# A change to a kernel

A Trainium2 kernel in Tile for eight cores. Each change is traced through the code before it is run; then its result is given, and at the end why.

## The inputs

From the reference program:

~~~python
D_MODEL = 2048
BATCH = 1
SEQ = 512
DEPTH = 1
D_MIX = D_MODEL
D_FOURIER = D_MIX // 2
N_FOURIER_GROUPS = 4
FOURIER_GROUP = D_FOURIER // N_FOURIER_GROUPS
D_MLSTM = D_MIX - D_FOURIER
N_MLSTM_HEADS = 4
HEAD_V = D_MLSTM // N_MLSTM_HEADS
HEAD_QK = HEAD_V // 2
D_QK = N_MLSTM_HEADS * HEAD_QK
N_GATES = 4 * N_MLSTM_HEADS
D_IN = D_FOURIER + 2 * D_QK + 2 * D_MLSTM + N_GATES
CHUNK = 64
D_FF = 5632
CONV_W = 3
N_MOD = 6
EPS = 1e-6
M_INIT = -1e30
kernel_name = "hybrid_fnet_mlstm_convffn_adaln_block"
_drawn_inputs = setup_float32
def setup_float32(seed: int = 0) -> dict:
    key = jax.random.key(0)
    ks = jax.random.split(key, 20)
    f32 = jnp.float32
    H = N_MLSTM_HEADS
    x = jax.random.normal(ks[0], (BATCH, SEQ, D_MODEL), f32)
    c = jax.random.normal(ks[1], (BATCH, D_MODEL), f32)
    w_ada = jax.random.normal(ks[2], (D_MODEL, N_MOD * D_MODEL), f32) * (0.5 * D_MODEL ** -0.5)
    b_ada = 0.02 * jax.random.normal(ks[3], (N_MOD * D_MODEL,), f32)
    norm1_w = 1.0 + 0.02 * jax.random.normal(ks[4], (D_MODEL,), f32)
    w_in = jax.random.normal(ks[5], (D_MODEL, D_IN), f32) * (D_MODEL ** -0.5)
    bi_f = -1.0 + 0.1 * jax.random.normal(ks[6], (H,), f32)
    bf_f = jnp.linspace(3.0, 6.0, H, dtype=f32) + 0.1 * jax.random.normal(ks[7], (H,), f32)
    bi_b = -1.0 + 0.1 * jax.random.normal(ks[8], (H,), f32)
    bf_b = jnp.linspace(3.0, 6.0, H, dtype=f32) + 0.1 * jax.random.normal(ks[9], (H,), f32)
    b_gates = jnp.concatenate([bi_f, bf_f, bi_b, bf_b])
    mlstm_norm_w = 1.0 + 0.02 * jax.random.normal(ks[10], (D_MLSTM,), f32)
    w_out = jax.random.normal(ks[11], (D_MIX, D_MODEL), f32) * (D_MIX ** -0.5)
    norm2_w = 1.0 + 0.02 * jax.random.normal(ks[12], (D_MODEL,), f32)
    w_up = jax.random.normal(ks[13], (D_MODEL, 2 * D_FF), f32) * (D_MODEL ** -0.5)
    w_conv = jax.random.normal(ks[14], (CONV_W, 2 * D_FF), f32) * (CONV_W ** -0.5)
    b_conv = 0.02 * jax.random.normal(ks[15], (2 * D_FF,), f32)
    w_down = jax.random.normal(ks[16], (D_FF, D_MODEL), f32) * (D_FF ** -0.5)
    norm_f_w = 1.0 + 0.02 * jax.random.normal(ks[17], (D_MODEL,), f32)
    return {"x": x, "c": c, "w_ada": w_ada, "b_ada": b_ada, "norm1_w": norm1_w,
            "w_in": w_in, "b_gates": b_gates, "mlstm_norm_w": mlstm_norm_w, "w_out": w_out,
            "norm2_w": norm2_w, "w_up": w_up, "w_conv": w_conv, "b_conv": b_conv,
            "w_down": w_down, "norm_f_w": norm_f_w}
def setup_float32(seed=0):
    import zlib
    import numpy as np
    out = dict(_drawn_inputs(seed))
    spreads = {}
    factors = {'norm1_w': 8.0, 'mlstm_norm_w': 27.951, 'norm2_w': 8.0, 'b_conv': 8.0, 'norm_f_w': 8.182}
    for name, (base, spread) in spreads.items():
        noise = np.random.default_rng([zlib.crc32(name.encode()), seed]).standard_normal(out[name].shape)
        drawn = base * np.exp(spread * noise) if base else spread * noise
        out[name] = __import__('jax').numpy.asarray(drawn.astype(out[name].dtype))
    for name, factor in factors.items():
        out[name] = (out[name] * factor).astype(out[name].dtype)
    return out
def setup_inputs():
    return {k: jnp.asarray(v).astype(jnp.bfloat16) for k, v in setup_float32(0).items()}
~~~

## The kernel

This version passes the check below. Parts that the changes do not touch are left out, as marked.

~~~python
import ml_dtypes
import numpy as np
import concourse.bass as bass
from concourse import mybir
BF = mybir.dt.bfloat16
F32 = mybir.dt.float32
ALU = mybir.AluOpType
ACT = mybir.ActivationFunctionType
GROUPS = [list(range(8))]
AXES = ("core_a", "core_b", "hbm")
EPS = 1e-6
P = 128
SEQ = 512
FF = 704
NCH = 11
def input_shard_spec():
    return {"w_out": (None, AXES), "w_down": (AXES, None)}
def _tables():
    t = np.arange(512)[:, None].astype(np.float64)
    s = np.arange(512)[None, :].astype(np.float64)
    ang = 2 * np.pi * ((t * s) % 512) / 512
    cs = np.concatenate([np.cos(ang)[:, 0:257], np.sin(ang)[:, 1:256]], axis=1)
# ... lines 23 to 38 left out
def kernel(tc, ins, outs):
# ... lines 40 to 42 left out
    d_bf = nc.inline_tensor(bft, "ktab_bf")
    d_f = nc.inline_tensor(f32t, "ktab_f")
    def allgather(dst, src, pat):
        with tc.collective(replica_groups=GROUPS, shared_outs=[dst], sems=1) as cc:
            (recv,) = cc.sems
            inc = cc.remote_dma_broadcast_einops(dst, src, remote_sem=recv, repeat=pat)
            cc.wait_inc(recv, inc, acquire=[dst])
# ... lines 50 to 52 left out
    def load(out_, in_, depth=3, after=None):
        if early_loads[0] > 0:
            early_loads[0] -= 1
            depth = max(depth, 4)
        i = nc.sync.dma_start(out=out_, in_=in_)
        if after is not None:
            tc.add_manual_dep(
                getattr(i, "ins", i),
                after.name,
                mybir.DependencyInfo(mybir.DependencyClass.Sync, mybir.DependencyReason.DATA),
                reason="keeps the queues free for the exchange",
            )
        if len(history) >= depth:
            tc.add_manual_dep(
                getattr(i, "ins", i),
                history[-depth].name,
                mybir.DependencyInfo(mybir.DependencyClass.Sync, mybir.DependencyReason.DATA),
                reason="bounded load queue",
            )
        history.append(getattr(i, "ins", i))
        if small:
            o, s_ = small.pop(0)
            nc.sync.dma_start(out=o, in_=s_)
    def alltoall(dst, src, pat="R P S F -> S P R F"):
        with tc.collective(replica_groups=GROUPS, shared_outs=[dst], sems=1) as cc:
            (recv,) = cc.sems
            inc = cc.remote_dma_broadcast_einops(dst, src, remote_sem=recv, rearrange=pat)
            cc.wait_inc(recv, inc, acquire=[dst])
    ET = mybir.EngineType
    with (
        tc.manual_schedule(engines={ET.PE, ET.SP, ET.Pool, ET.Activation, ET.DVE}),
        tc.sbuf_pool(name="keep", bufs=1) as kp,
        tc.psum_pool(name="pacc", bufs=4) as pacc,
        tc.psum_pool(name="ptp", bufs=2) as ptp,
        tc.psum_pool(name="psm", bufs=2) as psm,
    ):
        pidv = nc.vector.partition_id()
        pidg = nc.gpsimd.partition_id()
        identb = kp.tile([P, 128], BF, name="identb")
        cst = kp.tile([P, 4, 512], BF, name="cst")
        cgsg = kp.tile([P, 2, 2, 256], BF, name="cgsg")
        ftab = kp.tile([P, 5, 128], F32, name="ftab")
        identf, tri_le, tri_ge = ftab[:, 0, :], ftab[:, 1, :], ftab[:, 2, :]
        ones_f = kp.tile([P, 128], F32, name="ones_f")
        ones_b = kp.tile([P, 128], BF, name="ones_b")
        eps_t = kp.tile([P, 1], F32, name="eps_t")
# ... lines 99 to 101 left out
        eph = kp.tile([P, 1], F32, name="eph")
        nc.vector.memset(eph[:], 256 * EPS)
        rt1 = kp.tile([46, 128], BF, name="rt1")
        rt2 = kp.tile([64, 128], BF, name="rt2")
        vec1 = kp.tile([P, 46], F32, name="vec1")
        vec2 = kp.tile([P, 4, NCH], F32, name="vec2")
        bg = kp.tile([P, 16], BF, name="bg")
        nfw = kp.tile([P, 256], BF, name="nfw")
        mnw = kp.tile([P, 128], BF, name="mnw")
        modv = kp.tile([P, 12], F32, name="modv")
        sc = kp.tile([P, 16, 2], BF, name="sc")
        scf = kp.tile([P, 16], F32, name="scf")
        wout = kp.tile([P, 16, 256], BF, name="wout")
        wcs = kp.tile([P, 8, 2, 256], BF, name="wcs")
        wup = kp.tile([P, 16, 1472], BF, name="wup")
        xq = kp.tile([P, 2, 8, 260], F32, name="xq")
        xoT = kp.tile([P, 2, 512], BF, name="xoT")
# ... lines 119 to 125 left out
        ):
            ada_tiles = {}
            ada_src = ins["w_ada"].rearrange("(k p) c -> p k c", p=128)
            def load_ada(i, n=4, tile_=None):
                t = wap.tile([P, 16, 256], BF, name="wada") if tile_ is None else tile_
                s = 16 // n
                for q in range(n):
                    load(
                        t[:, s * q : s * q + s, :],
                        ada_src[:, s * q : s * q + s, bass.ds(pid * 256 + i * 2048, 256)],
                        depth=5 if i == 0 else 3,
                    )
                ada_tiles[i] = t
            def ada_add(i, ps):
                mo = modv[:, 2 * i : 2 * i + 2]
                nc.vector.tensor_add(mo, ps[:, :, 0], vec1[:, 16 + 2 * i : 18 + 2 * i])
                nc.vector.tensor_add(mo, mo, ps[:, :, 1])
            def ada_pieces(i):
                t = ada_tiles[i]
                ps = psm.tile([P, 2, 2], F32, name="sm")
                def gen():
                    for h in range(2):
                        for k in range(16):
                            nc.tensor.matmul(
                                ps[:, h, :], lhsT=t[:, k, h * 128 : h * 128 + 128], rhs=sc[:, k, :], start=(k == 0), stop=(k == 15)
                            )
                            yield
                return ps, gen()
            def calc_ada(i, add=True):
                t = ada_tiles[i]
                ps = psm.tile([P, 2, 2], F32, name="sm")
                for h in range(2):
                    for k in range(16):
                        nc.tensor.matmul(
                            ps[:, h, :],
                            lhsT=(t[k // 8][:, k % 8] if i == 5 else t[:, k])[:, h * 128 : h * 128 + 128],
                            rhs=sc[:, k, :],
                            start=(k == 0),
                            stop=(k == 15),
                        )
                if add:
                    ada_add(i, ps)
                return ps
            wg = p1.tile([P, 16, 16], BF, name="wg")
            wqk = p1.tile([P, 16, 128], BF, name="wqk")
            wuvo = p1.tile([P, 16, 384], BF, name="wuvo")
            xT = p1.tile([P, 16, 512], BF, name="xT")
            pb = p1.tile([P, 4, 384], BF, name="pb")
# ... lines 174 to 176 left out
            for i in range(4):
# ... lines 178 to 191 left out
                xt = px.tile([P, 2048], BF, name=f"xt{i}")
# ... lines 193 to 200 left out
            for q in range(2):
                load(wqk[:, 8 * q : 8 * q + 8, :], wsrc[:, 8 * q : 8 * q + 8, bass.ds(qbase, 128)])
            load(wg[:], wsrc[:, :, 4096:4112])
            for q in range(2):
                for b, c0 in enumerate((0, 2048, 3072)):
                    load(
                        wuvo[:, 8 * q : 8 * q + 8, b * 128 : b * 128 + 128],
                        wsrc[:, 8 * q : 8 * q + 8, bass.ds(pid * 128 + c0, 128)],
                    )
                if q == 1:
                    load(ftab[:], d_f[:, :].rearrange("p (a c) -> p a c", a=5))
            load(cst[:], d_bf[:, 128 : 128 + 2048].rearrange("p (a c) -> p a c", a=4))
            small.append((mnw[:], ins["mlstm_norm_w"][bass.ds(pid * 128, 128)].unsqueeze(0).to_broadcast([P, 128])))
            small.append((nfw[:], ins["norm_f_w"][bass.ds(pid * 256, 256)].unsqueeze(0).to_broadcast([P, 256])))
            for q in range(4):
                src = ins["b_conv"] if q == 0 else ins["w_conv"][q - 1]
                r0 = q * NCH
                small.append((rt2[r0 : r0 + 5, :], src[bass.ds(pid * FF, 640)].rearrange("(m p) -> m p", p=128)))
                small.append((rt2[r0 + 5 : r0 + 6, 0:64], src[bass.ds(pid * FF + 640, 64)].unsqueeze(0)))
                small.append((rt2[r0 + 5 : r0 + 6, 64:128], src[bass.ds(pid * FF + 5632 + 640, 64)].unsqueeze(0)))
                small.append(
                    (rt2[r0 + 6 : r0 + 11, :], src[bass.ds(pid * FF + 5632, 640)].rearrange("(m p) -> m p", p=128))
                )
            def load_wout():
                for q in range(4):
                    load(wout[:, 4 * q : 4 * q + 4, :], ins["w_out"].rearrange("(k p) c -> p k c", p=128)[:, 4 * q : 4 * q + 4, :])
                load(cgsg[:], d_bf[:, 2176 : 2176 + 1024].rearrange("p (a t c) -> p a t c", a=2, t=2))
            upsrc = ins["w_up"].rearrange("(k p) c -> p k c", p=128)
            def load_up(c0, c1, after=None, qs=range(4)):
                for q in qs:
                    for v in range(2):
                        load(
                            wup[:, 4 * q : 4 * q + 4, 768 * v + c0 : 768 * v + c1],
                            upsrc[:, 4 * q : 4 * q + 4, bass.ds(pid * FF + v * 5632 + c0, c1 - c0)],
                            after=after if q == qs[0] and v == 0 else None,
                        )
            junk = wcs[:, 0:4].rearrange("p a b c -> p (a b c)")
            rx = p1.tile([P, 4], F32, name="rx")
            g1 = p1.tile([P, 16], F32, name="g1")
            shl = p1.tile([P, 16, 2], BF, name="shl")
            wgf = p1.tile([P, 16, 16], F32, name="wgf")
            wg2 = p1.tile([P, 16, 32], BF, name="wg2")
            def x_tile(i):
                xt = xts[i]
                nc.scalar.activation(junk, xt[:], ACT.Square, accum_out=rx[:, i : i + 1])
                for hf in range(2):
                    tp = ptp.tile([P, 8, 128], BF, name="tp")
                    for k in range(8):
                        kk = hf * 8 + k
                        nc.tensor.transpose(tp[:, k, :], xt[:, kk * 128 : kk * 128 + 128], identb[:])
                    nc.vector.tensor_copy(xT[:, hf * 8 : hf * 8 + 8, i * 128 : i * 128 + 128], tp[:])
            def warm(n, src):
                t = pacc.tile([P, 512], F32, name="acc")
                for _ in range(n):
                    nc.tensor.matmul(t[:], lhsT=identb[:], rhs=src, start=True, stop=True)
            x_tile(0)
            x_tile(1)
            tps = ptp.tile([P, 64], BF, name="tp")
# ... lines 259 to 261 left out
            nc.vector.tensor_copy(sc[:, :, 0], scf[:])
            nc.vector.tensor_tensor(out=sc[:, :, 1], in0=scf[:], in1=sc[:, :, 0], op=ALU.subtract)
            wrm = kp.tile([P, 1], F32, name="wrm")
            nc.scalar.activation(wrm[:], eps_t[:], ACT.Sqrt)
            calc_ada(0)
            calc_ada(1)
            load_wout()
            load_ada(2)
            load_ada(3)
            mg = kp.tile([P, 8, 4], F32, name="mg")
# ... lines 272 to 282 left out
            nc.vector.tensor_copy(shv[:, :, :, 0], mg[:, :, 0:2])
            nc.vector.tensor_tensor(out=shv[:, :, :, 1], in0=mg[:, :, 0:2], in1=shv[:, :, :, 0], op=ALU.subtract)
            x_tile(3)
            warm(4, xts[0][:, 0:512])
            px_cm.__exit__(None, None, None)
            pm_cm = tc.sbuf_pool(name="pm", bufs=1, reuse_waits="tile")
            pm_ = pm_cm.__enter__()
            qkh = p1.tile([P, 16, 128], BF, name="qkh")
            qkl = p1.tile([P, 16, 128], BF, name="qkl")
            def split(k0, k1):
                for k in range(k0, k1):
                    nc.scalar.mul(qkh[:, k, :], wqk[:, k, :], g1[:, k : k + 1])
                    nc.vector.scalar_tensor_tensor(
                        out=qkl[:, k, :], in0=wqk[:, k, :], scalar=g1[:, k : k + 1], in1=qkh[:, k, :], op0=ALU.mult, op1=ALU.subtract
                    )
# ... lines 298 to 306 left out
            rxb = pm_.tile([P, 512], F32, name="mdg")
            split(8, 11)
            rxh = pm_.tile([P, 2, 4], F32, name="rxh")
            rxhb = pm_.tile([P, 4], BF, name="rxhb")
            rxd = pm_.tile([P, 2, 4, 128], BF, name="nmd", bufs=2)
# ... lines 312 to 321 left out
            sw = p1.tile([P, 4], F32, name="sw")
            gsh = p1.tile([P, 16], F32, name="gsh")
            gall = p1.tile([P, 4, 16], F32, name="gall")
            hdv = pidv // 2
            gsel = pm_.tile([P, 4, 4], F32, name="gsel")
            gI = [gsel[:, :, 0], gsel[:, :, 2]]
            fg = pm_.tile([P, 2, 4], F32, name="fg")
            ea = pm_.tile([P, 2, 4], F32, name="ea")
            def gates_shift():
                pgs = psm.tile([P, 16], F32, name="sm")
                for e in range(2):
                    for k in range(16):
                        nc.tensor.matmul(
                            pgs[:],
                            lhsT=shl[:, k, e : e + 1].to_broadcast([P, 128]),
                            rhs=wg[:, k, :],
                            start=(e == 0 and k == 0),
                            stop=(e == 1 and k == 15),
                        )
                nc.vector.tensor_tensor(out=gsh[:], in0=pgs[:], in1=bg[:], op=ALU.add)
            def gates_tile(pg, i):
                for k in range(16):
                    nc.tensor.matmul(
                        pg[:, i, :], lhsT=xT[:, k, i * 128 : i * 128 + 128], rhs=wg2[:, k, :], start=(k == 0), stop=(k == 15)
                    )
# ... lines 347 to 360 left out
            def shift_half(q):
                for m in range(3):
                    for k in range(8 * q, 8 * q + 8):
                        nc.tensor.matmul(
                            psw[:, q, m, :],
                            lhsT=wuvo[:, k, m * 128 : m * 128 + 128],
                            rhs=shl[:, k, :],
                            start=(k % 8 == 0),
                            stop=(k % 8 == 7),
                        )
            brow = p1.tile([P, 384], F32, name="brow")
            Fc = pm_.tile([P, 2, 4], F32, name="Fc")
            av = pm_.tile([P, 2, 4], F32, name="av")
            mrow = [pm_.tile([1, 512], BF, name=f"mrow{d}") for d in range(2)]
            emv = pm_.tile([P, 2, 4], F32, name="emv")
            Dm = [pm_.tile([P, 4, 512], BF, name=f"Dm{d}") for d in range(2)]
            zer = pm_.tile([P, 4], F32, name="zer")
            nc.gpsimd.memset(zer[:], 0.0)
            le = pm_.tile([P, 2, 2, 4], F32, name="le")
            lf = le[:, 0]
            ex = le[:, 1]
            lehl = pm_.tile([P, 2, 2, 2, 4], BF, name="lehl")
            tri_b = pm_.tile([P, 2, 128], BF, name="tri_b")
# ... lines 384 to 400 left out
            def forget_sums():
                pf = psm.tile([P, 2, 4], F32, name="sm")
# ... lines 403 to 414 left out
            arows = [pm_.tile([1, 512], F32, name=f"arow{d}") for d in range(2)]
            def scan_rows(d):
                pr = ptp.tile([1, 512], F32, name="tp")
                for i in range(4):
                    nc.tensor.transpose(pr[0:1, i * 128 : i * 128 + 128], av[:, d, i : i + 1], identf)
                nc.scalar.copy(arows[d][:], pr[:])
            def scan(d):
                arow = arows[d]
                rev = slice(None) if d == 0 else slice(None, None, -1)
                nc.vector.tensor_tensor_scan(
                    out=mrow[d][:, rev],
                    data0=arow[:, rev],
                    data1=arow[:, rev],
                    initial=-1e30,
                    op0=ALU.max,
                    op1=ALU.max,
                )
            def row_max(d):
                mb = ptp.tile([P, 512], F32, name="tp")
                nc.tensor.matmul(mb[:], lhsT=ones_b[0:1, :], rhs=mrow[d][:], start=True, stop=True)
                nmd = pm_.tile([P, 4, 128], F32, name="nmd", bufs=2)
# ... lines 436 to 450 left out
            def guard():
                pmc = psm.tile([P, 2, 4], F32, name="sm")
# ... lines 453 to 463 left out
            def scale_v(k0, k1):
                for k in range(k0, k1):
                    nc.vector.tensor_scalar(
                        out=wuvo[:, k, :], in0=wuvo[:, k, :], scalar1=g1[:, k : k + 1], scalar2=None, op0=ALU.mult
                    )
            def scale_p(k0, k1):
                for k in range(k0, k1):
                    nc.gpsimd.tensor_scalar(
                        out=wuvo[:, k, :], in0=wuvo[:, k, :], scalar1=g1[:, k : k + 1], scalar2=None, op0=ALU.mult
                    )
            def scale_s(k0, k1):
                for k in range(k0, k1):
                    nc.scalar.mul(wuvo[:, k, :], wuvo[:, k, :], g1[:, k : k + 1])
            pq_ = pacc.tile([P, 512], F32, name="acc")
            for k in range(16):
                nc.tensor.matmul(pq_[:], lhsT=qkh[:, k, :], rhs=xT[:, k, :], start=(k == 0), stop=False)
                nc.tensor.matmul(pq_[:], lhsT=qkl[:, k, :], rhs=xT[:, k, :], start=False, stop=(k == 15))
                if k == 5:
                    gates_shift()
                    pg = psm.tile([P, 4, 32], F32, name="sm")
# ... lines 484 to 490 left out
                if k == 10:
                    psw = psm.tile([P, 2, 3, 2], F32, name="sm")
                    shift_half(0)
                    prx = ptp.tile([P, 512], F32, name="tp")
# ... lines 495 to 500 left out
                if k == 13:
                    psq = psm.tile([P, 2], F32, name="sm")
# ... lines 503 to 512 left out
            qf = p1.tile([P, 512], F32, name="qf")
            qhl = p1.tile([P, 2, 512], BF, name="qhl")
# ... lines 515 to 520 left out
            sw2 = p1.tile([P, 2, 3], F32, name="sw2")
# ... lines 522 to 524 left out
            for m in range(3):
                dgb = p1.tile([P, 128], BF, name=f"dgb{m}")
# ... lines 527 to 529 left out
            for c0 in (0, 256):
                cs_ = slice(c0, c0 + 256)
                nc.vector.scalar_tensor_tensor(
                    out=qhl[:, 1, cs_], in0=qf[:, cs_], scalar=sw[:, 0:1], in1=qhl[:, 0, cs_], op0=ALU.add, op1=ALU.subtract
                )
            qks = xq[:].rearrange("p n r f -> p (n r f)")[:, 0:4096].bitcast(BF).rearrange("p (r f) -> p r f", r=8)
            allgather(qks, qhl[:].rearrange("p a t -> p (a t)"), "R p f -> S p R f")
            scale_s(10, 12)
            nc.scalar.activation(wrm[:], eps_t[:], ACT.Exp)
            Pm = Dm
            qk = pm_.tile([P, 2, 2, 512], BF, name="qk")
            def unpack_qk():
                for e in (1, 0):
                    nc.vector.tensor_copy(
                        qk[:, e].rearrange("p b t -> p (b t)"),
                        qks.rearrange("p (g a) t -> p g a t", a=2)[:, bass.ds(hdv, 1), e, :].rearrange("p g t -> p (g t)"),
                    )
                load_ada(4, tile_=xq[:].rearrange("p n r f -> p (n r f)")[:, 0:2048].bitcast(BF).rearrange("p (k c) -> p k c", k=16))
                load_up(0, 256, qs=(0, 1))
            for i in range(4):
                pa = pacc.tile([P, 384], F32, name="acc")
                ks = (0, 1, 2, 3, 4, 5, 6, 7, 14, 8, 9, 12, 13, 15, 10, 11) if i == 0 else range(16)
                for n, k in enumerate(ks):
                    nc.tensor.matmul(
                        pa[:], lhsT=xT[:, k, i * 128 : i * 128 + 128], rhs=wuvo[:, k, :], start=(n == 0), stop=(n == 15)
                    )
                    if i == 1 and k == 3:
                        scan_rows(0)
                        scan(0)
                    if i == 1 and k == 6:
                        scan_rows(1)
                    if i == 1 and k == 11:
# ... lines 562 to 567 left out
                if i == 0:
                    forget_sums()
                    pbr = ptp.tile([P, 384], F32, name="tp")
# ... lines 571 to 576 left out
                if i == 2:
                    for t in range(4):
                        st = pacc.tile([P, 512], F32, name="acc")
                        for n, (a, b) in enumerate(((0, 0), (0, 1), (1, 0))):
                            nc.tensor.matmul(
                                st[:], lhsT=qk[:, 1, a, t * 128 : t * 128 + 128], rhs=qk[:, 0, b, :], start=(n == 0), stop=(n == 2)
                            )
                        for d in range(2):
                            lo, hi = (t * 128, 512) if d == 0 else (0, (t + 1) * 128)
                            nc.vector.scalar_tensor_tensor(
                                out=Pm[d][:, t, lo:hi],
# ... lines 588 to 594 left out
                    sgo = pm_.tile([P, 4, 128], F32, name="nmd", bufs=2)
                    nc.scalar.activation(sgo[:, 0:3], pb[:, 0:3, 256:384], ACT.Tanh, scale=0.5)
            nc.scalar.activation(sgo[:, 3], pb[:, 3, 256:384], ACT.Tanh, scale=0.5)
            folds = {}
            def fold(r, pool=ptp):
                g, hf = r // 2, r % 2
                pw = pool.tile([P, 2, 256], F32, name="tp" if pool is ptp else "acc")
                for a in range(2):
                    for t in range(2):
                        nc.tensor.matmul(
                            pw[:, a, :],
                            lhsT=cgsg[:, a, t, hf * 128 : hf * 128 + 128],
                            rhs=wout[:, 2 * g + t, :],
                            start=(t == 0),
                            stop=(t == 1),
                        )
                folds[r] = pw
            def fold_out(r, engine):
                if engine == "v":
                    nc.vector.tensor_copy(wcs[:, r], folds[r][:])
                else:
                    nc.scalar.copy(wcs[:, r], folds[r][:])
            nc.gpsimd.tensor_scalar(out=sgo[:], in0=sgo[:], scalar1=8.0, scalar2=8.0, op0=ALU.mult, op1=ALU.add)
            nc.gpsimd.tensor_tensor(
                out=sgo[:], in0=sgo[:], in1=mnw[:].unsqueeze(1).to_broadcast([P, 4, 128]), op=ALU.mult
            )
            def pv_lists(j):
                return ((0, list(range(0, j + 1))), (1, list(range(j, 4))))
            pden = psm.tile([P, 2, 4], F32, name="sm")
            for j in range(4):
                for d, tl in pv_lists(j):
                    for n, i in enumerate(tl):
                        nc.tensor.matmul(
                            pden[:, d, j : j + 1],
# ... lines 629 to 634 left out
            for j in range(4):
                pv = pacc.tile([P, 2, 128], F32, name="acc")
# ... lines 637 to 646 left out
            pf_ = ptp.tile([P, 512], F32, name="tp")
            for t in range(4):
                nc.tensor.matmul(pf_[:], lhsT=pb[:, t, 0:128], rhs=cst[:, t, :], start=(t == 0), stop=(t == 3))
            dn = pm_.tile([P, 2, 4], F32, name="dn")
            nc.vector.scalar_tensor_tensor(out=dn[:], in0=pden[:], scalar=-1.0, in1=emv[:], op0=ALU.mult, op1=ALU.max)
            nc.vector.tensor_tensor(out=dn[:], in0=dn[:], in1=pden[:], op=ALU.max)
            nc.vector.reciprocal(dn[:], dn[:])
            hss = kp.tile([P, 4], F32, name="hss")
            hjk = pm_.tile([P, 128], BF, name="hjk")
            hfa = pm_.tile([P, 4, 128], F32, name="nmd", bufs=2)
# ... lines 657 to 663 left out
            hjv = pm_.tile([P, 128], BF, name="hjv")
# ... lines 665 to 667 left out
            fab = kp.tile([P, 512], BF, name="fab")
            fabs = kp.tile([P, 8, 512], BF, name="fabs")
            nc.vector.tensor_copy(fab[:], pf_[:])
            nc.scalar.activation(wrm[:], eps_t[:], ACT.Sqrt)
            hsg = kp.tile([P, 8, 4], F32, name="hsg")
            hsb = kp.tile([P, 512], BF, name="hsb")
            hgs = kp.tile([P, 8, 512], BF, name="hgs")
            cc_cm = tc.collective(replica_groups=GROUPS, shared_outs=[hsg[:], fabs[:], hgs[:]], sems=3)
            cc = cc_cm.__enter__()
            def send(n, dst, src):
                inc = cc.remote_dma_broadcast_einops(dst, src, remote_sem=cc.sems[n], repeat="R p f -> S p R f")
                cc.wait_inc(cc.sems[n], inc, acquire=[dst])
            send(0, hsg[:], hss[:])
            send(1, fabs[:], fab[:])
            for r in range(5):
                fold(r, pacc if r else ptp)
            hr = kp.tile([P, 4], F32, name="hr")
            hgv = hsg[:].rearrange("p (g e) i -> p g e i", e=2)
            nc.vector.tensor_copy(hr[:], hgv[:, bass.ds(hdv, 1), 0, :].rearrange("p g i -> p (g i)"))
            nc.vector.tensor_tensor(
                out=hr[:], in0=hr[:], in1=hgv[:, bass.ds(hdv, 1), 1, :].rearrange("p g i -> p (g i)"), op=ALU.add
            )
            nc.scalar.activation(hr[:], hr[:], ACT.Sqrt, bias=eph[:])
            nc.vector.reciprocal(hr[:], hr[:])
            for r in range(4):
                fold_out(r, "s")
# ... lines 694 to 696 left out
            tph = psm.tile([P, 512], BF, name="sm")
            for j in range(4):
                hg = pm_.tile([P, 128], BF, name="hg", bufs=4)
# ... lines 700 to 705 left out
            ci = nc.vector.tensor_copy(hsb[:], tph[:])
            load_up(0, 256, after=getattr(ci, "ins", ci), qs=range(2, 4))
            send(2, hgs[:], hsb[:])
            cc_cm.__exit__(None, None, None)
            fold(5)
            fold(6, pacc)
            fold(7, pacc)
            fold_out(4, "v")
            fold_out(5, "s")
            fold_out(6, "v")
            fold_out(7, "s")
            g2 = kp.tile([P, 2], F32, name="g2")
            gg = kp.tile([P, 2], F32, name="gg")
            def gains(ps4):
                ada_add(4, ps4)
                nc.vector.scalar_tensor_tensor(
                    out=g2[:], in0=modv[:, 8:10], scalar=1.0, in1=vec1[:, 44:46], op0=ALU.add, op1=ALU.mult
                )
                nc.vector.tensor_tensor(out=gg[:], in0=g2[:], in1=modv[:, 4:6], op=ALU.mult)
            pm_cm.__exit__(None, None, None)
        with tc.sbuf_pool(name="ph2", bufs=1, reuse_waits="tile") as p2:
            wdn = p2.tile([P, 6, 2048], BF, name="wdn")
            x1T = p2.tile([P, 2, 512], BF, name="x1T")
            pw_cm = tc.sbuf_pool(name="pw", bufs=1)
            pw = pw_cm.__enter__()
            yp = []
            yg = []
            def up_w(k, m):
                if m < 5:
                    return wup[:, k, m * 128 : m * 128 + 128]
                if m > 5:
                    return wup[:, k, 768 + (m - 6) * 128 : 768 + (m - 5) * 128]
                return wup[:, k, 640:768]
            tps = ptp.tile([P, 64], BF, name="tp")
            nc.tensor.transpose(tps[:, 0:44], rt2[0:44, :], identb[0:44, 0:44])
            nc.vector.tensor_copy(vec2[:], tps[:, 0:44].rearrange("p (a m) -> p a m", a=4))
            ssq = p2.tile([P, 4], F32, name="ssq")
            ssg = p2.tile([P, 8, 4], F32, name="ssg")
# ... lines 744 to 749 left out
            for n in range(2):
                pay = pw.tile([P, 520], BF, name=f"pay{n}")
# ... lines 752 to 755 left out
            def up_part(m, n, t, rs=range(8)):
                if (m, t) not in pus:
                    pus[m, t] = pacc.tile([P, 512], F32, name="acc")
                w = 256 + t
                for r in rs:
                    up_last[0] = nc.tensor.matmul(
                        pus[m, t][:, 0:w],
                        lhsT=up_w(2 * r + n, m),
                        rhs=xgs[n][:, r, 256 * t : 256 * t + w],
                        start=(n == 0 and r == 0),
                        stop=(n == 1 and r == 7),
                    )
            def fourier(n):
                ns = slice(n * 128, n * 128 + 128)
                pE = pacc.tile([P, 512], F32, name="acc")
                pO = pacc.tile([P, 512], F32, name="acc")
# ... lines 772 to 777 left out
                ev = pw.tile([P, 257], F32, name=f"ev{n}")
                nc.scalar.copy(ev[:], pE[:, 0:257])
                y = pw.tile([P, 512], F32, name=f"y{n}")
# ... lines 781 to 790 left out
                z_ = pw.tile([P, 512], F32, name=f"yg{n}")
# ... lines 792 to 796 left out
            with tc.collective(replica_groups=GROUPS, shared_outs=[xgs[0], xgs[1], ssg[:]], sems=4) as cc:
                def send(n, dst, src):
                    inc = cc.remote_dma_broadcast_einops(dst, src, remote_sem=cc.sems[n], repeat="R p f -> S p R f")
                    cc.wait_inc(cc.sems[n], inc, acquire=[dst])
                for n in range(2):
                    ns = slice(n * 128, n * 128 + 128)
                    pm1 = pacc.tile([P, 512], F32, name="acc")
# ... lines 804 to 820 left out
                    sq = pw.tile([P, 512], BF, name=f"sq{n}")
# ... lines 822 to 826 left out
                pss = psm.tile([P, 4], F32, name="sm")
# ... lines 828 to 834 left out
            pw_cm.__exit__(None, None, None)
            pt_cm = tc.sbuf_pool(name="pt", bufs=1, reuse_waits="tile")
            pt = pt_cm.__enter__()
            act = pt.tile([P, 6, 512], BF, name="act")
            nc.gpsimd.memset(act[0:64, 5, :], 0.0)
            cb = p2.tile([P, NCH], F32, name="cb")
            z = p2.tile([P, NCH, 514], BF, name="z")
# ... lines 842 to 844 left out
            def load_down(after):
                nc.gpsimd.memset(wdn[0:64, 5, :], 0.0)
                for k in range(5):
                    for q in range(2):
                        load(
                            wdn[:, k, q * 1024 : q * 1024 + 1024],
                            ins["w_down"][k * 128 : k * 128 + 128, q * 1024 : q * 1024 + 1024],
                            after=after if k == 0 and q == 0 else None,
                        )
                load(wdn[64:128, 5, :], ins["w_down"][640:704, :])
            r2 = p2.tile([P, 4], F32, name="r2")
# ... lines 856 to 858 left out
            dg2 = p2.tile([P, 2, 4, 128], BF, name="dg2")
# ... lines 860 to 866 left out
            r2b = p2.tile([P, 512], F32, name="r2b")
# ... lines 868 to 880 left out
            def conv(m):
                t1 = pt.tile([P, 512], F32, name="t1", bufs=2)
# ... lines 883 to 888 left out
                u = pt.tile([P, 512], BF, name="u", bufs=2)
# ... lines 890 to 894 left out
            def finish_tile(m):
                u = conv(m)
                if m < 5:
                    sil[m] = pt.tile([P, 512], BF, name="sa", bufs=2)
                    nc.scalar.activation(sil[m][:], u[:], ACT.Silu)
                elif m == 5:
                    s5 = pt.tile([P, 512], BF, name="sa", bufs=2)
                    nc.scalar.activation(s5[64:128, :], u[0:64, :], ACT.Silu)
                    nc.vector.tensor_tensor(out=act[64:128, 5, :], in0=s5[64:128, :], in1=u[64:128, :], op=ALU.mult)
                else:
                    nc.vector.tensor_tensor(out=act[:, m - 6, :], in0=sil[m - 6][:], in1=u[:], op=ALU.mult)
# ... lines 906 to 908 left out
            prb = ptp.tile([P, 512], F32, name="tp")
# ... lines 910 to 917 left out
            for q in range(2):
                t = pt.tile([P, 8, 256], BF, name="stg", bufs=2)
# ... lines 920 to 926 left out
            g2b = p2.tile([P, 256], BF, name="g2b")
# ... lines 928 to 930 left out
            acc5 = p2.tile([P, 256], F32, name="acc5")
            a5hl = p2.tile([P, 2, 256], BF, name="a5hl")
            def gate2_part(k0, k1):
                for k in range(k0, k1):
                    w5 = halves[k // 8][:, k % 8, :]
                    if k == 0:
                        nc.vector.tensor_scalar(out=acc5[:], in0=w5, scalar1=scf[:, 0:1], scalar2=None, op0=ALU.mult)
                    else:
                        nc.vector.scalar_tensor_tensor(
                            out=acc5[:], in0=w5, scalar=scf[:, k : k + 1], in1=acc5[:], op0=ALU.mult, op1=ALU.add
                        )
                if k1 == 16:
                    nc.vector.tensor_copy(a5hl[:, 0], acc5[:])
                    nc.vector.tensor_tensor(out=a5hl[:, 1], in0=acc5[:], in1=a5hl[:, 0], op=ALU.subtract)
            unpack(0, r2b)
            x1t = p2.tile([P, 4, 256], BF, name="x1t")
            for n in range(2):
                tp = ptp.tile([P, 512], BF, name="tp")
# ... lines 949 to 951 left out
            g2r = p2.tile([P, 256], F32, name="g2r")
            pgr = None
            def gate2_row():
                for e in range(2):
                    nc.tensor.matmul(pgr[:], lhsT=ones_b[:], rhs=a5hl[:, e], start=(e == 0), stop=(e == 1))
                nc.vector.tensor_tensor(out=g2r[:], in0=pgr[:], in1=g2b[:], op=ALU.add)
# ... lines 958 to 981 left out
            frs = [pt.tile([P, 8, 129], F32, name=f"fr{i}") for i in range(4)]
# ... lines 983 to 986 left out
            def down_mm(i, pd, c, ks, first_, last_):
                for n, k in enumerate(ks):
                    nc.tensor.matmul(
                        pd[:],
                        lhsT=act[:, k, i * 128 : i * 128 + 128],
                        rhs=wdn[:, k, c * 512 : c * 512 + 512],
                        start=(first_ and n == 0),
                        stop=(last_ and n == len(ks) - 1),
                    )
            def down_evac(i, pd, c):
                dst = stgs[i][:, 2 * c : 2 * c + 2, :].rearrange("p s c -> p (s c)")
                if i == 0 and c % 2 == 1:
                    nc.vector.tensor_copy(dst, pd[:])
                else:
                    evac_last[0] = nc.scalar.copy(dst, pd[:])
            def exchange(i):
                inc = cc.remote_dma_broadcast_einops(rsts[i], stgs[i][:], remote_sem=cc.sems[i], rearrange="R P S F -> S P R F")
                cc.wait_inc(cc.sems[i], inc, acquire=[rsts[i]])
                return rsts[i]
            red_sum = {}
            evac_last = [None]
            def reduce_sum(i, rst):
                if i == 3:
                    pq = []
                    for h in range(2):
                        ph = psm.tile([P, 128], F32, name="sm")
                        for r in range(8):
                            nc.tensor.matmul(
                                ph[:], lhsT=identb[:], rhs=rst[:, r, h * 128 : h * 128 + 128], start=(r == 0), stop=(r == 7)
                            )
                        pq.append(ph[:])
                else:
                    ta = pt.tile([P, 512], F32, name="t1", bufs=2)
                    tb = pt.tile([P, 512], F32, name="t1", bufs=2)
                    for o, r0 in ((ta, 0), (tb, 4)):
                        nc.vector.tensor_tensor(
                            out=o[:].rearrange("p (r c) -> p r c", r=2), in0=rst[:, r0 : r0 + 2], in1=rst[:, r0 + 2 : r0 + 4], op=ALU.add
                        )
                    nc.vector.tensor_tensor(out=ta[:], in0=ta[:], in1=tb[:], op=ALU.add)
                    pq = tb[:, 0:256]
                    nc.vector.tensor_tensor(out=pq, in0=ta[:, 0:256], in1=ta[:, 256:512], op=ALU.add)
                red_sum[i] = pq if i == 3 else [pq]
            def reduce(i):
                pq = red_sum[i]
                x2 = pt.tile([P, 256], F32, name="x2", bufs=2)
                w = 256 // len(pq)
                for n, part in enumerate(pq):
                    hs = slice(n * w, n * w + w)
                    nc.vector.tensor_tensor(out=x2[:, hs], in0=part, in1=g2r[:, hs], op=ALU.mult)
                    nc.vector.tensor_tensor(out=x2[:, hs], in0=x2[:, hs], in1=x1t[:, i, hs], op=ALU.add)
                fp = pt.tile([P, 129], F32, name="fp", bufs=2)
                jk = pt.tile([P, 256], BF, name="jk")
                nc.scalar.activation(jk[:], x2[:], ACT.Square, accum_out=fp[:, 128:129])
                nc.vector.tensor_tensor(out=fp[:, 0:128].bitcast(BF), in0=x2[:], in1=nfw[:], op=ALU.mult)
                return fp
            def gather(i, fp):
                inc = cc.remote_dma_broadcast_einops(frs[i][:], fp[:], remote_sem=cc.sems[4 + i], repeat="R p f -> S p R f")
                cc.wait_inc(cc.sems[4 + i], inc, acquire=[frs[i][:]])
                return frs[i]
            def emit(i, fr):
                rr = pt.tile([P, 1], F32, name="rr", bufs=2)
                nc.vector.reduce_sum(
                    rr[:], fr[:, :, 128:129].rearrange("p r o -> p (r o)"), axis=mybir.AxisListType.X
                )
                nc.scalar.activation(rr[:], rr[:], ACT.Sqrt, scale=1.0 / 2048, bias=eps_t[:])
                nc.vector.reciprocal(rr[:], rr[:])
                ot = pt.tile([P, 8, 256], BF, name="ot", bufs=2)
                if i == 3:
                    nc.scalar.mul(ot[:, 6:8], fr[:, 6:8, 0:128].bitcast(BF), rr[:])
                    for r0 in (0, 3):
                        nc.vector.tensor_scalar(
                            out=ot[:, r0 : r0 + 3], in0=fr[:, r0 : r0 + 3, 0:128].bitcast(BF), scalar1=rr[:], scalar2=None, op0=ALU.mult
                        )
                        nc.sync.dma_start(
                            out=out[0, i * 128 : i * 128 + 128, r0 * 256 : r0 * 256 + 768],
                            in_=ot[:, r0 : r0 + 3].rearrange("p r c -> p (r c)"),
                        )
                    nc.scalar.dma_start(
                        out=out[0, i * 128 : i * 128 + 128, 1536:2048], in_=ot[:, 6:8].rearrange("p r c -> p (r c)")
                    )
                else:
                    nc.vector.tensor_scalar(out=ot[:], in0=fr[:, :, 0:128].bitcast(BF), scalar1=rr[:], scalar2=None, op0=ALU.mult)
                    nc.sync.dma_start(out=out[0, i * 128 : i * 128 + 128, :], in_=ot[:].rearrange("p r c -> p (r c)"))
            early = (0, 1, 2, 3, 5)
            rst = fr = None
            for i in range(4):
                stgs[i] = pt.tile([P, 8, 256], BF, name="stg", bufs=2)
                if i == 0:
                    pds = [pacc.tile([P, 512], F32, name="acc") for c in range(4)]
                    for c in range(4):
                        down_mm(i, pds[c], c, early, True, False)
                    for c in range(4):
                        down_mm(i, pds[c], c, (4,), False, True)
                        down_evac(i, pds[c], c)
                    gate2_part(10, 16)
                else:
                    for c in range(4):
                        pd = pacc.tile([P, 512], F32, name="acc")
                        down_mm(i, pd, c, early + (4,), True, True)
                        down_evac(i, pd, c)
                        if c == 0 and i == 2:
                            emit(0, fr)
                        if c == 1:
                            if i == 1:
                                pgr = psm.tile([P, 256], F32, name="sm")
                                gate2_row()
                            reduce_sum(i - 1, rst)
                if i == 1:
# ... lines 1095 to 1109 left out
            emit(2, fr2)
            cc_cm.__exit__(None, None, None)
            emit(3, fr)
            pt_cm.__exit__(None, None, None)
~~~

## The check

Each version is built for the chip and then run in the instruction-level simulator with its race detector on. The run must end, and the outputs must be finite and agree with the reference within bounds. A version can fail by a data race, a semaphore race, a deadlock, NaN or inf, wrong values, a read of memory that it has not written, or a refusal by the build. The simulator fills memory that was never written with NaN and refuses most reads of bytes that still belong to an earlier tile. Tile gives a tile its slot at its first write; tiles of one tag take their slots in the order in which the code first writes them, while other ready work may be reordered; a deadlock over slots is found when the kernel is built. The race detector takes semaphore waits and drains, with what follows from them, as order. Queue order serves between TensorE's matmuls and transposes, except in the row-tile case below; on another engine it does not order a compute instruction's write after an earlier compute instruction's read, whatever the distance. It also counts as data races, when nothing orders them, two engines on one PSUM bank and 32-partition quadrant, reads included; two matmuls from different row tiles of one tiling mode into one bank and quadrant; and two Pool instructions in which different Q7 cores both read or both write the same 16 partitions, the cores being counted from each operand's start partition. A wait on an engine's compute instruction covers its earlier compute instructions. Most reads of SBUF or PSUM bytes last written under another tensor's name are refused, padding included.

## Change 1, to the kernel above

~~~diff
--- before.py
+++ after.py
@@ -90,7 +90,8 @@
         pidg = nc.gpsimd.partition_id()
         identb = kp.tile([P, 128], BF, name="identb")
         cst = kp.tile([P, 4, 512], BF, name="cst")
-        cgsg = kp.tile([P, 2, 2, 256], BF, name="cgsg")
+        cgsg = kp.tile([P, 2, 256], BF, name="cgsg")
+        alt = kp.tile([P, 1], F32, name="alt")
         ftab = kp.tile([P, 5, 128], F32, name="ftab")
         identf, tri_le, tri_ge = ftab[:, 0, :], ftab[:, 1, :], ftab[:, 2, :]
         ones_f = kp.tile([P, 128], F32, name="ones_f")
@@ -221,10 +222,17 @@
                 small.append(
                     (rt2[r0 + 6 : r0 + 11, :], src[bass.ds(pid * FF + 5632, 640)].rearrange("(m p) -> m p", p=128))
                 )
+            wmi = p1.tile([P, 4, 256], BF, name="wmi")
+            w128 = p1.tile([P, 4, 256], BF, name="w128")
             def load_wout():
-                for q in range(4):
-                    load(wout[:, 4 * q : 4 * q + 4, :], ins["w_out"].rearrange("(k p) c -> p k c", p=128)[:, 4 * q : 4 * q + 4, :])
-                load(cgsg[:], d_bf[:, 2176 : 2176 + 1024].rearrange("p (a t c) -> p a t c", a=2, t=2))
+                src = ins["w_out"].rearrange("(k p) c -> p k c", p=128)
+                grp = ins["w_out"][0:1024, :].rearrange("(g f) c -> f g c", f=256)
+                load(wout[:, 0:4, :], src[:, 0:8:2, :])
+                load(wout[1:128, 4:8, :], grp[255:128:-1, :, :])
+                load(w128[:], grp[128:129, :, :].to_broadcast([P, 4, 256]))
+                load(cgsg[:], d_bf[:, 2176 : 2176 + 1024].rearrange("p (a t c) -> p a t c", a=2, t=2)[:, :, 0, :])
+                for q in range(2, 4):
+                    load(wout[:, 4 * q : 4 * q + 4, :], src[:, 4 * q : 4 * q + 4, :])
             upsrc = ins["w_up"].rearrange("(k p) c -> p k c", p=128)
             def load_up(c0, c1, after=None, qs=range(4)):
                 for q in qs:
@@ -265,6 +273,7 @@
             nc.scalar.activation(wrm[:], eps_t[:], ACT.Sqrt)
             calc_ada(0)
             calc_ada(1)
+            nc.gpsimd.memset(wout[0:1, 4:8, :], 0.0)
             load_wout()
             load_ada(2)
             load_ada(3)
@@ -535,6 +544,9 @@
             qks = xq[:].rearrange("p n r f -> p (n r f)")[:, 0:4096].bitcast(BF).rearrange("p (r f) -> p r f", r=8)
             allgather(qks, qhl[:].rearrange("p a t -> p (a t)"), "R p f -> S p R f")
             scale_s(10, 12)
+            nc.gpsimd.tensor_tensor(out=wmi[:], in0=wout[:, 0:4], in1=wout[:, 4:8], op=ALU.subtract)
+            nc.gpsimd.tensor_tensor(out=wout[:, 0:4], in0=wout[:, 0:4], in1=wout[:, 4:8], op=ALU.add)
+            nc.gpsimd.tensor_copy(alt[:], cgsg[:, 0, 128:129])
             nc.scalar.activation(wrm[:], eps_t[:], ACT.Exp)
             Pm = Dm
             qk = pm_.tile([P, 2, 2, 512], BF, name="qk")
@@ -599,21 +611,16 @@
             def fold(r, pool=ptp):
                 g, hf = r // 2, r % 2
                 pw = pool.tile([P, 2, 256], F32, name="tp" if pool is ptp else "acc")
-                for a in range(2):
-                    for t in range(2):
-                        nc.tensor.matmul(
-                            pw[:, a, :],
-                            lhsT=cgsg[:, a, t, hf * 128 : hf * 128 + 128],
-                            rhs=wout[:, 2 * g + t, :],
-                            start=(t == 0),
-                            stop=(t == 1),
-                        )
+                for a, w in enumerate((wout, wmi)):
+                    nc.tensor.matmul(
+                        pw[:, a, :], lhsT=cgsg[:, a, hf * 128 : hf * 128 + 128], rhs=w[:, g, :], start=True, stop=True
+                    )
                 folds[r] = pw
-            def fold_out(r, engine):
-                if engine == "v":
-                    nc.vector.tensor_copy(wcs[:, r], folds[r][:])
-                else:
-                    nc.scalar.copy(wcs[:, r], folds[r][:])
+            def fold_out(r):
+                nc.vector.scalar_tensor_tensor(
+                    out=wcs[:, r, 0], in0=w128[:, r // 2, :], scalar=alt[:], in1=folds[r][:, 0], op0=ALU.mult, op1=ALU.add
+                )
+                nc.scalar.copy(wcs[:, r, 1], folds[r][:, 1])
             nc.gpsimd.tensor_scalar(out=sgo[:], in0=sgo[:], scalar1=8.0, scalar2=8.0, op0=ALU.mult, op1=ALU.add)
             nc.gpsimd.tensor_tensor(
                 out=sgo[:], in0=sgo[:], in1=mnw[:].unsqueeze(1).to_broadcast([P, 4, 128]), op=ALU.mult
@@ -667,7 +674,7 @@
             )
             fab = kp.tile([P, 512], BF, name="fab")
             fabs = kp.tile([P, 8, 512], BF, name="fabs")
-            nc.vector.tensor_copy(fab[:], pf_[:])
+            nc.scalar.copy(fab[:], pf_[:])
             nc.scalar.activation(wrm[:], eps_t[:], ACT.Sqrt)
             hsg = kp.tile([P, 8, 4], F32, name="hsg")
             hsb = kp.tile([P, 512], BF, name="hsb")
@@ -681,6 +688,10 @@
             send(1, fabs[:], fab[:])
             for r in range(5):
                 fold(r, pacc if r else ptp)
+            for r in range(4):
+                nc.vector.scalar_tensor_tensor(
+                    out=wcs[:, r, 0], in0=w128[:, r // 2, :], scalar=alt[:], in1=folds[r][:, 0], op0=ALU.mult, op1=ALU.add
+                )
             hr = kp.tile([P, 4], F32, name="hr")
             hgv = hsg[:].rearrange("p (g e) i -> p g e i", e=2)
             nc.vector.tensor_copy(hr[:], hgv[:, bass.ds(hdv, 1), 0, :].rearrange("p g i -> p (g i)"))
@@ -690,7 +701,7 @@
             nc.scalar.activation(hr[:], hr[:], ACT.Sqrt, bias=eph[:])
             nc.vector.reciprocal(hr[:], hr[:])
             for r in range(4):
-                fold_out(r, "s")
+                nc.scalar.copy(wcs[:, r, 1], folds[r][:, 1])
             ps2, pieces = ada_pieces(2)
             for _ in range(14):
                 next(pieces, None)
@@ -710,10 +721,8 @@
             fold(5)
             fold(6, pacc)
             fold(7, pacc)
-            fold_out(4, "v")
-            fold_out(5, "s")
-            fold_out(6, "v")
-            fold_out(7, "s")
+            for r in range(4, 8):
+                fold_out(r)
             g2 = kp.tile([P, 2], F32, name="g2")
             gg = kp.tile([P, 2], F32, name="gg")
             def gains(ps4):
@@ -1087,10 +1096,10 @@
                         if c == 0 and i == 2:
                             emit(0, fr)
                         if c == 1:
-                            if i == 1:
-                                pgr = psm.tile([P, 256], F32, name="sm")
-                                gate2_row()
                             reduce_sum(i - 1, rst)
+                        if c == 3 and i == 1:
+                            pgr = psm.tile([P, 256], F32, name="sm")
+                            gate2_row()
                 if i == 1:
                     fr = gather(0, reduce(0))
                 rst = exchange(i)
~~~

### Trace

1. The hunks in order.
   - `cgsg` drops from [P,2,2,256] to [P,2,256] bf16, and `alt` [P,1] F32 is new, both in `keep`.
   - `wmi` and `w128` [P,4,256] bf16 are new in `p1`. `load_wout` becomes a strided load, a reversed load, a broadcast load, the half table and two plain quarters.
   - A Pool memset of `wout[0:1, 4:8, :]` goes before `load_wout()`.
   - Three Pool instructions after `scale_s(10, 12)` make `wmi`, the in-place sum and `alt`.
   - `fold` has one matmul per `a`. `fold_out` splits between DVE and ACT.
   - `fab` is copied by ACT.
   - Four DVE evacuations come before `hr`, four ACT copies come after it, and `fold_out(r)` runs for 4..7.
   - `pgr` and `gate2_row()` move from c == 1 to c == 3 at i == 1, tag `sm`.

2. Do the loads put the right rows in place? `src[:, 0:8:2, :]` has k = 0, 2, 4, 6, so `wout[p, g]` holds row 256g+p. `grp[255:128:-1]` has f = 255 down to 129, which is 127 rows. They go to partitions 1..127, so p=1 gets f=255, p=64 gets 192 and p=127 gets 129: always 256-p. Four groups of 256 columns match `wout[1:128, 4:8, :]`. `w128` takes f=128 of each group onto all partitions. The range(2, 4) quarters fill slots 8..15. The shapes agree.

3. Who writes partition 0 of slots 4..7? The reversed load skips it, and `nc.gpsimd.memset(wout[0:1, 4:8, :], 0.0)` writes it under the same name. All 128 partitions of both operands are therefore written before the Pool add. Memset and DMA touch disjoint partitions, and any overlap judged by Tile only orders them. No NaN enters here.

4. Is the folded algebra equal to the old sum? The old code summed t=0 and t=1, with f = 128t+p against table column c. The new table read is `[:, :, 0, :]`, f = p.
   - With a as cosine, rows f and 256-f share a value, so `wout[:, g]` must hold the sum. With a as sine they differ in sign, so `wmi` must hold the difference.
   - f=0 has no mirror: the zero row serves it. f=128 has sine 0 and cosine (-1)^c times the table's scale.
   - `alt` is `cgsg[:, 0, 128:129]`, the value at f=p, c=128: scale times (-1)^p. Output partition p stands for c = 128·hf+p, whose parity is that of p, so the same `alt` serves hf 0 and 1.
   - The table body is left out in `_tables`; names and the old indexing support the cosine/sine reading but do not show its values.
   For r=0, 3 and 7 the groups are 0, 1 and 3, and `w128[:, r // 2, :]` picks the same.

5. How much precision goes? The sum and difference are rounded once to bf16. `wcs` is bf16 too, so the error is of the same order as an existing rounding, and `alt` is F32 holding a bf16 value exactly. This leaves a small risk against the bound.

6. Are the Pool instructions ordered? The first reads `wout[:, 0:4]` and `wout[:, 4:8]` and writes `wmi`; the second overwrites `wout[:, 0:4]` in place. The second's write after the first's read is a same-engine hazard that queue order does not cover under the check. Both accesses are recorded on the same tile, and Tile tracks write-after-read and emits the wait. The second's in-place form writes each element over the one it reads. Both start at partition 0 with 128 partitions, so each core keeps to its own 16. SBUF operands only: legal for Pool.

7. Can those Pool instructions block for ever? They wait for the `wout` and `cgsg` loads on SP. Those loads wait for earlier loads in `history` and at most for the earlier memset. Nothing in them waits for a later Pool instruction. PE folds wait for Pool, and Pool does not wait for PE here. No cycle appears.

8. The matmuls. `pw` [P,2,256] F32 is exactly 2048 bytes, one bank. The a=0 matmul uses start and stop, then a=1 starts again and clears the bits of the bank. The Trainium skill's PSUM page says that only bits are cleared and data stays. Nothing accumulates after either, so columns 0..255 survive.

9. Does the split evacuation collide? DVE reads `folds[r][:, 0]` while ACT may read `folds[r][:, 1]`, the same bank in all quadrants; reads against reads count as a conflict. Both belong to one tile, and Tile serializes same-bank pairs of different engines within a tensor. That also makes the DVE read follow the a=1 matmul, traced before it. For r=0..3 DVE comes first and ACT later; for 4..7 DVE then ACT. ACT waits on DVE, and `hr`'s Sqrt on ACT waits on DVE work behind the four evacuations, all earlier in the trace. No loop.

10. The slots. r=0 takes `tp`; r=1..4 take the four `acc`; r=5 takes `tp`, whose other holder `pf_` is now freed by ACT's `fab` copy. r=6 and 7 need the slots of r=1 and 2, both of whose readers are traced before `fold(5)`. Their DVE and ACT readers need no later PE work. The order stays feasible.

11. Operands of the new DVE form: `w128` bf16 in SBUF, `alt` [P,1] F32, one PSUM input, bf16 SBUF output of 256 columns. One PSUM input is allowed by the Trainium skill's PSUM page. `wcs[:, 0:4]` was scratch `junk` for ACT; that is a view of the same tile, so the overwrite is tracked. Every half of each `wcs[:, r]` is written, index 0 by DVE and 1 by ACT.

12. `gate2_row` now runs at i=1, c=3. `a5hl` is finished by `gate2_part(10, 16)` at i=0. The first reader of `g2r` in the printed lines is `reduce(0)`, called after the c loop of i=1, so the write still precedes it. `reduce_sum(0)` uses `t1` tiles, not `sm`, and does not touch `g2r`.

13. Load count: the new `load_wout` makes six loads where there were five, so one `small` item is popped earlier, and none is lost. Space: +4096 in `p1`, -1024 plus `alt` in `keep`, about 3 KiB up. With parts left out the total cannot be formed. The negative step sits on the DRAM side and the destination's dim 0 steps by single partitions; the Trainium skill does not say that such a source is refused.

14. Weighing: no certain fault was found. The riskiest new access is the pair of DVE and ACT reads in one bank, closed by same-bank serialization within `folds[r]`; the next is the in-place `wout` sum, closed by the tracked write-after-read. What remains is rounding, space and the reversed source. The forecast is that the version passes.

Verdict before the run: it passes the check (chance of passing: 77 in 100).

### Result

The version was refused by the build.

~~~text
ValueError: I-325: neuron-cc cannot compile the DMA traced at kernel.py:68. Its source access pattern on w_out is [[-256, 127], [65536, 4], [1, 256]] ([step, count] in elements, after Bass reshaped it to match the other side), starting at element 65280. Dim 0 has a step of -256, and only a later dim may step backwards through DRAM. Issue one DMA for each step of dim 0, or copy in forward order and reorder afterwards (a matmul with a flipped identity reverses the partitions of finite values).
~~~

## Trying a fix

The build refuses the load of `grp[255:128:-1, :, :]` into `wout[1:128, 4:8, :]`, which change 1 added in `load_wout`. Row f of w_out starts at element 256f, so the slice starts at 255*256 = 65280 and dim 0 is [-256, 127]; [65536, 4] is the group and [1, 256] the row. Dim 0 may not step backwards through DRAM, and here it feeds the partitions. No other printed DMA reverses. The repair must put row 256-p on partition p, with zero on partition 0. One DMA per row would take 127. A forward load plus one flipped-identity matmul per two groups does it. The result lies in PSUM, closed to Pool, so DVE forms sum and difference; the difference can overwrite the forward rows, which makes `wmi` unnecessary.

~~~diff
--- before.py
+++ after.py
@@ -223,5 +223,4 @@
                     (rt2[r0 + 6 : r0 + 11, :], src[bass.ds(pid * FF + 5632, 640)].rearrange("(m p) -> m p", p=128))
                 )
-            wmi = p1.tile([P, 4, 256], BF, name="wmi")
             w128 = p1.tile([P, 4, 256], BF, name="w128")
             def load_wout():
@@ -229,5 +228,5 @@
                 grp = ins["w_out"][0:1024, :].rearrange("(g f) c -> f g c", f=256)
                 load(wout[:, 0:4, :], src[:, 0:8:2, :])
-                load(wout[1:128, 4:8, :], grp[255:128:-1, :, :])
+                load(wout[:, 4:8, :], src[:, 1:8:2, :])
                 load(w128[:], grp[128:129, :, :].to_broadcast([P, 4, 256]))
                 load(cgsg[:], d_bf[:, 2176 : 2176 + 1024].rearrange("p (a t c) -> p a t c", a=2, t=2)[:, :, 0, :])
@@ -274,5 +273,4 @@
             calc_ada(0)
             calc_ada(1)
-            nc.gpsimd.memset(wout[0:1, 4:8, :], 0.0)
             load_wout()
             load_ada(2)
@@ -545,6 +543,14 @@
             allgather(qks, qhl[:].rearrange("p a t -> p (a t)"), "R p f -> S p R f")
             scale_s(10, 12)
-            nc.gpsimd.tensor_tensor(out=wmi[:], in0=wout[:, 0:4], in1=wout[:, 4:8], op=ALU.subtract)
-            nc.gpsimd.tensor_tensor(out=wout[:, 0:4], in0=wout[:, 0:4], in1=wout[:, 4:8], op=ALU.add)
+            nc.vector.memset(wcs[:, 7, 0, 0:1], 0.0)
+            nc.vector.tensor_copy(wcs[:, 7, 0, 1:128], identb[:, 127:0:-1])
+            wflat = wout[:].rearrange("p k c -> p (k c)")
+            for h in range(2):
+                wlo = wflat[:, 512 * h : 512 * h + 512]
+                whi = wflat[:, 1024 + 512 * h : 1536 + 512 * h]
+                pfl = pacc.tile([P, 512], F32, name="acc")
+                nc.tensor.matmul(pfl[:], lhsT=wcs[:, 7, 0, 0:128], rhs=whi, start=True, stop=True)
+                nc.vector.tensor_tensor(out=whi, in0=wlo, in1=pfl[:], op=ALU.subtract)
+                nc.vector.tensor_tensor(out=wlo, in0=wlo, in1=pfl[:], op=ALU.add)
             nc.gpsimd.tensor_copy(alt[:], cgsg[:, 0, 128:129])
             nc.scalar.activation(wrm[:], eps_t[:], ACT.Exp)
@@ -612,7 +618,7 @@
                 g, hf = r // 2, r % 2
                 pw = pool.tile([P, 2, 256], F32, name="tp" if pool is ptp else "acc")
-                for a, w in enumerate((wout, wmi)):
+                for a in range(2):
                     nc.tensor.matmul(
-                        pw[:, a, :], lhsT=cgsg[:, a, hf * 128 : hf * 128 + 128], rhs=w[:, g, :], start=True, stop=True
+                        pw[:, a, :], lhsT=cgsg[:, a, hf * 128 : hf * 128 + 128], rhs=wout[:, 4 * a + g, :], start=True, stop=True
                     )
                 folds[r] = pw
~~~

Every DRAM source now steps forward. Column p of the flip picks row 128-p of the second half, hence f = 256-p; column 0 is zero. The flip borrows `wcs[:, 7]`, rewritten by `fold_out(7)`, and dropping `wmi` saves 2048 bytes per partition. The two `acc` tiles have their readers traced at once, so slots should not block. Left are the unseen space total, the broadcast `w128` load, the unprinted table symmetry, and rounding. None outweighs a likely pass. Chance of passing: 76 in 100.

The patched version passed the check.

The run confirms that the build accepts the forward load and that the outputs agree with the reference within bounds; the patched version was not run on a chip. The patch cures the fault. It gives up `wmi` and Pool's sum and difference, which DVE now forms after two added matmuls. The forecast's "Every DRAM source now steps forward" is too wide: the `w128` source has step 0 in dim 0.

## Why change 1 failed

The deciding rule comes from the build's message: a DMA source may step backwards through DRAM only in a later dim. f lies outermost in `grp` because the destination's dim 0 is the partitions, so the reversed slice put the backward step where it is refused.

Before the change nothing needed reversed rows. `load_wout` read `w_out` forwards, and `fold` summed t = 0 and t = 1 against both halves of the table, so the build met no negative step in these loads.

On a chip. The build refuses this version, so no program exists and nothing reaches a chip.

The trace in hindsight. Step 13 went wrong. It met the place and closed it with "The negative step sits on the DRAM side and the destination's dim 0 steps by single partitions". It took the absence of a known rule as permission for a new kind of operand.

Step 2 computed the indices of `grp[255:128:-1]` correctly, but did not write the source as [step, count] pairs. The printed `"(g f) c -> f g c"` and the slice give -256 in dim 0. The other reversal in the printed kernel, `rev` in `scan`, is a compute access along the free dim of an SBUF row, so it supports nothing about a DMA source in DRAM. The patched version keeps its reversal on that side, in the copy of `identb[:, 127:0:-1]`. Step 14 still listed "the reversed source" as a remaining risk, without following it.

The other counts of step 13 hold on recount: six loads against five, and 4096 - 1024 + 4 = 3076 bytes of growth before padding.

To carry over. When a change adds a reversed slice to a DMA source in DRAM, write the source as [step, count] pairs, reshaped to match the other side, and see which dim holds the negative step. In dim 0 the build refuses it. The message offers one DMA for each step of dim 0, or a forward copy that is reordered afterwards; here the forward load with a flipped-identity matmul, which serves for finite values, passed.
